# Stick-breaking attention: the strict causal mask moves from the score matmuls into the scan, and the shifted values are read from a scratch with one extra zero row

A Trainium2 kernel in raw Bass, reviewed for correctness before it was run.

## The reference

~~~python
import math
import jax, jax.numpy as jnp
from jax import lax
import numpy as np
D_MODEL = 1024
BATCH = 1
SEQ = 2048
DEPTH = 1
HEAD_DIM = 64
DIFF_V_DIM = 2 * HEAD_DIM
DIFF_HEADS = D_MODEL // (2 * DIFF_V_DIM)
SB_HEAD_DIM = HEAD_DIM
SB_HEADS = D_MODEL // (2 * SB_HEAD_DIM)
MIX_WIDTH = DIFF_HEADS * DIFF_V_DIM + SB_HEADS * SB_HEAD_DIM
DIFF_QK = DIFF_HEADS * 2 * HEAD_DIM
DIFF_V = DIFF_HEADS * DIFF_V_DIM
SB_QKV = SB_HEADS * SB_HEAD_DIM
IN_COLS = 2 * DIFF_QK + DIFF_V + 3 * SB_QKV
ROPE_DIM = HEAD_DIM // 4
ROPE_THETA = 500000.0
D_FF = ((8 * D_MODEL // 3 + 255) // 256) * 256
Q_BLOCK = 128
NORM_EPS = 1e-5
kernel_name = "hybrid_diffattn_stickbreaking_swiglu"
def rmsnorm(x, g, eps=NORM_EPS):
    xf = x.astype(jnp.float32)
    y = xf * lax.rsqrt(jnp.mean(xf * xf, axis=-1, keepdims=True) + eps)
    return (y * g.astype(jnp.float32)).astype(x.dtype)
def partial_rope(t, positions):
    half = ROPE_DIM // 2
    inv_freq = ROPE_THETA ** (-jnp.arange(half, dtype=jnp.float32) / half)
    ang = positions.astype(jnp.float32)[..., None] * inv_freq
    cos = jnp.cos(ang)[:, :, None, :]
    sin = jnp.sin(ang)[:, :, None, :]
    tf = t.astype(jnp.float32)
    x1, x2, rest = tf[..., :half], tf[..., half:ROPE_DIM], tf[..., ROPE_DIM:]
    return jnp.concatenate([x1 * cos - x2 * sin, x2 * cos + x1 * sin, rest], axis=-1)
def to_blocks(t):
    b, s = t.shape[:2]
    return t.reshape(b, s // Q_BLOCK, Q_BLOCK, *t.shape[2:]).swapaxes(0, 1)
def from_blocks(t):
    nb, b, qb = t.shape[:3]
    return t.swapaxes(0, 1).reshape(b, nb * qb, *t.shape[3:])
def differential_attention(q, k, v, lam):
    b, s = q.shape[:2]
    scale = HEAD_DIM ** -0.5
    key_idx = jnp.arange(s)
    def block(args):
        qb, i = args
        sc = jnp.einsum('bqhd,bkhd->bhqk', qb, k) * scale
        q_idx = i * Q_BLOCK + jnp.arange(Q_BLOCK)
        causal = key_idx[None, :] <= q_idx[:, None]
        sc = jnp.where(causal, sc, -jnp.inf)
        p = jax.nn.softmax(sc, axis=-1).reshape(b, DIFF_HEADS, 2, Q_BLOCK, s)
        a = p[:, :, 0] - lam * p[:, :, 1]
        return jnp.einsum('bhqk,bkhd->bqhd', a, v)
    out = lax.map(block, (to_blocks(q), jnp.arange(s // Q_BLOCK)))
    return from_blocks(out)
def stick_breaking_attention(q, k, v):
    b, s = q.shape[:2]
    scale = SB_HEAD_DIM ** -0.5
    key_idx = jnp.arange(s)
    def block(args):
        qb, i = args
        z = jnp.einsum('bqhd,bkhd->bhqk', qb, k) * scale
        q_idx = i * Q_BLOCK + jnp.arange(Q_BLOCK)
        strict = key_idx[None, :] < q_idx[:, None]
        log_beta = jax.nn.log_sigmoid(z)
        log_1mb = jnp.where(strict, jax.nn.log_sigmoid(-z), 0.0)
        later = lax.cumsum(log_1mb, axis=3, reverse=True) - log_1mb
        a = jnp.where(strict, jnp.exp(log_beta + later), 0.0)
        return jnp.einsum('bhqk,bkhd->bqhd', a, v)
    out = lax.map(block, (to_blocks(q), jnp.arange(s // Q_BLOCK)))
    return from_blocks(out)
def setup_inputs(seed: int = 0) -> dict:
    key = jax.random.key(seed)
    ks = jax.random.split(key, 18)
    f32 = jnp.float32
    def nrm(k, shape, scale):
        return jax.random.normal(k, shape, f32) * scale
    def gain(k, shape):
        return 1.0 + 0.02 * jax.random.normal(k, shape, f32)
    x = jax.random.normal(ks[0], (BATCH, SEQ, D_MODEL), f32)
    offset = jax.random.randint(ks[1], (BATCH, 1), 0, 1024, dtype=jnp.int32)
    positions = offset + jnp.arange(SEQ, dtype=jnp.int32)[None, :]
    return {
        "x": x,
        "positions": positions,
        "norm_attn_g": gain(ks[2], (DEPTH, D_MODEL)),
        "w_in": nrm(ks[3], (DEPTH, D_MODEL, IN_COLS), D_MODEL ** -0.5),
        "lambda_q1": nrm(ks[4], (DEPTH, HEAD_DIM), 0.1),
        "lambda_k1": nrm(ks[5], (DEPTH, HEAD_DIM), 0.1),
        "lambda_q2": nrm(ks[6], (DEPTH, HEAD_DIM), 0.1),
        "lambda_k2": nrm(ks[7], (DEPTH, HEAD_DIM), 0.1),
        "diff_subln_g": gain(ks[8], (DEPTH, DIFF_V_DIM)),
        "sb_norm_g": gain(ks[9], (DEPTH, SB_HEAD_DIM)),
        "w_out": nrm(ks[10], (DEPTH, MIX_WIDTH, D_MODEL), MIX_WIDTH ** -0.5),
        "norm_ffn_g": gain(ks[11], (DEPTH, D_MODEL)),
        "w_gate": nrm(ks[12], (DEPTH, D_MODEL, D_FF), D_MODEL ** -0.5),
        "w_up": nrm(ks[13], (DEPTH, D_MODEL, D_FF), D_MODEL ** -0.5),
        "w_down": nrm(ks[14], (DEPTH, D_FF, D_MODEL), D_FF ** -0.5),
        "final_norm_g": gain(ks[15], (D_MODEL,)),
    }
def reference(x, positions, norm_attn_g, w_in, lambda_q1, lambda_k1, lambda_q2, lambda_k2,
              diff_subln_g, sb_norm_g, w_out, norm_ffn_g, w_gate, w_up, w_down, final_norm_g):
    b, s, _ = x.shape
    f32 = jnp.float32
    for layer in range(DEPTH):
        lambda_init = 0.8 - 0.6 * math.exp(-0.3 * layer)
        h = rmsnorm(x, norm_attn_g[layer])
        proj = h @ w_in[layer]
        o1 = DIFF_QK
        o2 = o1 + DIFF_QK
        o3 = o2 + DIFF_V
        o4 = o3 + SB_QKV
        o5 = o4 + SB_QKV
        dq = proj[..., :o1].reshape(b, s, 2 * DIFF_HEADS, HEAD_DIM)
        dk = proj[..., o1:o2].reshape(b, s, 2 * DIFF_HEADS, HEAD_DIM)
        dv = proj[..., o2:o3].reshape(b, s, DIFF_HEADS, DIFF_V_DIM).astype(f32)
        dq = partial_rope(dq, positions)
        dk = partial_rope(dk, positions)
        lam = (jnp.exp(jnp.sum(lambda_q1[layer].astype(f32) * lambda_k1[layer].astype(f32)))
               - jnp.exp(jnp.sum(lambda_q2[layer].astype(f32) * lambda_k2[layer].astype(f32)))
               + lambda_init)
        d_out = differential_attention(dq, dk, dv, lam)
        d_out = rmsnorm(d_out, diff_subln_g[layer]) * (1.0 - lambda_init)
        d_out = d_out.reshape(b, s, DIFF_V).astype(x.dtype)
        sq = proj[..., o3:o4].reshape(b, s, SB_HEADS, SB_HEAD_DIM).astype(f32)
        sk = proj[..., o4:o5].reshape(b, s, SB_HEADS, SB_HEAD_DIM).astype(f32)
        sv = proj[..., o5:].reshape(b, s, SB_HEADS, SB_HEAD_DIM).astype(f32)
        s_out = stick_breaking_attention(sq, sk, sv)
        s_out = rmsnorm(s_out, sb_norm_g[layer]).reshape(b, s, SB_QKV).astype(x.dtype)
        mix = jnp.concatenate([d_out, s_out], axis=-1)
        x = x + mix @ w_out[layer]
        h2 = rmsnorm(x, norm_ffn_g[layer])
        x = x + (jax.nn.silu(h2 @ w_gate[layer]) * (h2 @ w_up[layer])) @ w_down[layer]
    return rmsnorm(x, final_norm_g)
_drawn_inputs = setup_inputs
def setup_inputs(seed=0):
    import zlib
    import numpy as np
    out = dict(_drawn_inputs(seed))
    spreads = {}
    factors = {'lambda_k1': 3.969,
     'lambda_q2': 4.241,
     'diff_subln_g': 5.965,
     'sb_norm_g': 4.571,
     'norm_ffn_g': 4.836,
     'final_norm_g': 2.862}
    for name, (base, spread) in spreads.items():
        noise = np.random.default_rng([zlib.crc32(name.encode()), seed]).standard_normal(out[name].shape)
        drawn = base * np.exp(spread * noise) if base else spread * noise
        out[name] = __import__('jax').numpy.asarray(drawn.astype(out[name].dtype))
    for name, factor in factors.items():
        out[name] = (out[name] * factor).astype(out[name].dtype)
    return out
~~~

## The kernel before

This version passed the check below.

Parts that the change does not touch are left out, as marked.

~~~python
import math
from contextlib import ExitStack
import numpy as np
import concourse.bass as bass
from concourse import mybir
F32 = mybir.dt.float32
F32R = mybir.dt.float32r
BF16 = mybir.dt.bfloat16
I32 = mybir.dt.int32
ALU = mybir.AluOpType
ACT = mybir.ActivationFunctionType
AX = mybir.AxisListType
ds = bass.ds
P = 128
SEQ = 2048
D_MODEL = 1024
HEAD_DIM = 64
D_FF = 2816
FT = D_FF // P
EPS = 1e-5
KC = D_MODEL // P
TOK_TILES = SEQ // P
BLK = 512
BLOCKS = SEQ // BLK
TPB = BLK // P
GROUP = 512
HEADS = GROUP // HEAD_DIM
QK_TILES = GROUP // P
COL = {"dq": 0, "dk": 512, "dv": 1024, "sq": 1536, "sk": 2048, "sv": 2560}
SCALE = HEAD_DIM ** -0.5
LAMBDA_INIT = 0.8 - 0.6 * math.exp(-0.3 * 0)
MAGIC = 1.5 * 2 ** 23
# ... lines 33 to 36 left out
TWO_PI = two_pi_parts()
def link(eng, sem, value, instruction):
    instruction.then_inc(sem, 1)
    eng.wait_ge(sem, value)
QK_ORDER = ["sq", "sk", "dq", "dk"]
TILES = len(QK_ORDER) * QK_TILES
FIRST_ROT = 2 * QK_TILES * BLOCKS
UNITS = TILES * BLOCKS
HALVES = 2 * TPB
TURNED = HEAD_DIM // 8
LINE = 512
FIRST_HALVES, SECOND_HALVES = slice(0, 2 * TURNED), slice(2 * TURNED, 4 * TURNED)
V_SPLITS = {UNITS - 7: (0,), UNITS - 6: (1,), UNITS - 5: (2,), UNITS - 4: (3,), UNITS - 3: (4,), UNITS - 2: (5, 6)}
SUM_OPS = 8
SUMS_EARLY = 120
SUMS_ALL = SUM_OPS * FT
def sum_step(pool, w_stream, sums_dram, sums_stored, n):
    def part_of(part, f):
        return w_stream[KC + 2 * f + part % 2, :, part // 2 * GROUP:(part // 2 + 1) * GROUP]
    add_parts(pool, sums_dram, sums_stored, n, FT, part_of)
def add_parts(pool, sums_dram, sums_stored, n, tiles, part_of):
    lane, op, group = n % 2, n // 2 % SUM_OPS, n // (2 * SUM_OPS)
    f, done = 2 * group + lane, SUM_OPS * group + op
# ... lines 60 to 71 left out
def phase_project(nc, D, sums_dram, sums_stored, ident, ident_bf, causal, strict, qk_scratch, v_scratch, H, first_free):
    ctx = ExitStack()
    with ctx:
        sem = lambda n: ctx.enter_context(nc.semaphore("p_" + n))
# ... lines 76 to 111 left out
        bank = [ctx.enter_context(nc.psum_tensor(f"p_ps{i}", [P, BLK], F32)) for i in range(BLOCKS)]
        turn_bank = [ctx.enter_context(nc.psum_tensor(f"p_turn{i}", [P, BLK], F32)) for i in range(4)]
# ... lines 114 to 141 left out
        def _(sp):
# ... lines 143 to 146 left out
            def store(o):
                n, b = unit_of(o)
                sp.wait_ge(unit_done, BLOCKS + o + 1)
                for part_no, src in ((0, out_hi), (1, out_lo)):
                    rows = qk_scratch[part_no, n * P:(n + 1) * P, b * BLK:(b + 1) * BLK]
                    sp.dma_start(rows.rearrange("(m y) t -> y m t", m=2), src[:, b, :].bitcast(F32)).then_inc(stored[b], 16)
            def swap(o):
                sp.wait_ge(raw_copied, o - FIRST_ROT + 1)
# ... lines 155 to 158 left out
                elif n >= 12:
                    sp.wait_ge(v_lo_split, n - 7)
                sp.dma_start(v_raw[v_slot(n)][:], D["w_v"][n // KC, n % KC]).then_inc(v_loaded[v_slot(n)], 16)
            def store_v(m):
                sp.wait_ge(v_copied, m + 1)
                group, t = divmod(m, TOK_TILES)
                sp.dma_start(v_scratch[group, t * P:(t + 1) * P, :], v_out[:, m % 2, :]).then_inc(v_stored[m % 2], 16)
            def load_x(b, half):
                part = slice(2 * half, 2 * half + 2)
                sp.dma_start(x_slot[b % 2][:, part, :], x_blocks[b][:, part, :]).then_inc(x_loaded[load_of(TPB * b + 2 * half)], 16)
            for t in range(TPB):
                sp.dma_start(x_slot[0][:, t, :], x_tiles[t]).then_inc(x_loaded[t], 16)
            load_w(0)
# ... lines 172 to 174 left out
            sp.dma_start(raw_causal[:, 0, :], D["causal"]).then_inc(causal_loaded, 16)
            sp.dma_start(raw_causal[:, 1, :], D["strict"]).then_inc(causal_loaded, 16)
            sp.wait_ge(turned, HALVES)
            for half in range(2):
# ... lines 179 to 192 left out
            for n in range(2, TILES):
                if n + 2 < TILES:
                    load_w(n + 2)
                if n == 2 * QK_TILES:
                    sp.wait_ge(pool_chain, 20 * 2)
                    for k in range(4):
                        load_v(k)
# ... lines 200 to 223 left out
            for i in range(2):
                sp.wait_ge(v_stored[i], 16 * (TOK_TILES // 2 + 1))
            load_values(sp, H["v_sb"][0], v_scratch, 0, H["values"][0])
            for a, b, done in ((INNER[1], LAST_TILE, "outer"), (0, INNER[0], "outer"), (INNER[0], INNER[1], "inner")):
# ... lines 228 to 231 left out
        def _(pool):
            step = [0]
            def chain(instruction):
                step[0] += 1
                link(pool, pool_chain, step[0], instruction)
# ... lines 237 to 247 left out
            pool.tensor_copy(causal[:], raw_causal[:, 0, :]).then_inc(masks_cast, 1)
            pool.tensor_copy(strict[:], raw_causal[:, 1, :]).then_inc(masks_cast, 1)
            pool.wait_ge(ident_loaded, 16)
            pool.tensor_copy(ident_bf[:], ident[:]).then_inc(masks_cast, 1)
            pool.wait_ge(masks_cast, 3)
            for g in range(4, 2 * BLOCKS):
# ... lines 254 to 275 left out
        def _(act):
# ... lines 277 to 328 left out
            def copy_v(m):
                act.wait_ge(v_projected, m + 1)
                if m >= 2:
                    act.wait_ge(v_stored[m % 2], 16 * (m // 2))
                act.activation(v_out[:, m % 2, :], bank[m % BLOCKS][:], ACT.Copy).then_inc(v_copied, 1)
            act.dma_start(g_row[:], D["g_attn"][0].partition_broadcast(P)).then_inc(g_loaded, 16)
            act.dma_start(ident[:], D["ident"]).then_inc(ident_loaded, 16)
# ... lines 336 to 359 left out
            for n in range(2, TILES):
                if n == 2 * QK_TILES:
                    act.wait_ge(pool_chain, 20 * 2)
                    act.activation(sinT[:], sinT[:], ACT.Sin).then_inc(table_ready, 1)
                    act.activation(cosT[:], cosT[:], ACT.Sin).then_inc(table_ready, 1)
# ... lines 365 to 385 left out
        def _(dve):
# ... lines 387 to 412 left out
            def rotated_lo(o):
# ... lines 414 to 417 left out
                dve.wait_ge(raw_copied, rot + 1)
                dve.tensor_tensor(turned_qk[slot], raw_qk[slot], cos, ALU.mult).then_inc(dve_chain, 1)
                dve.wait_ge(swapped[b % 2], 32 * (rot // 2 + 1))
                link(dve, dve_chain, rot * 2 + 2, dve.tensor_tensor(swapped_qk[slot], swapped_qk[slot], sin, ALU.mult))
                dve.tensor_tensor(turned_qk[slot], turned_qk[slot], swapped_qk[slot], ALU.add).then_inc(summed, 1)
                dve.wait_ge(summed, rot + 1)
                dve.wait_ge(stored[b], n * 32 + 32)
                dve.wait_ge(hi_out, o + 1)
                dve.tensor_tensor(out_lo[:, b, :], turned_qk[slot], out_hi[:, b, :].bitcast(F32), ALU.subtract).then_inc(unit_done, 1)
            def split_v(n):
                dve.wait_ge(v_hi_split, n + 1)
# ... lines 429 to 477 left out
        def _(pe):
# ... lines 479 to 509 left out
            for m in range(2 * TOK_TILES):
# ... lines 511 to 515 left out
                for c in range(KC):
                    if t == 0:
                        pe.wait_ge(v_lo_split, group * KC + c + 1)
                    for k, (h, w) in enumerate(((hT_hi, v_hi), (hT_lo, v_hi), (hT_hi, v_lo))):
                        mm = pe.matmul(bank[m % BLOCKS][:], h[t // TPB][:, c, t % TPB * P:(t % TPB + 1) * P], w[c][:], start=(c == 0 and k == 0),
# ... lines 521 to 524 left out
CHUNK = 1024
CHUNK_TILES = CHUNK // P
PAIRS_OF_MAPS = 8
DIFF_PAIRS = 4
COLS = 2 * HEAD_DIM
HALF_SEQ = SEQ // 2
LAST_TILE = (TOK_TILES - 1) * P
ROUNDS = [(TOK_TILES - 1, None)] + [(TOK_TILES - 2 - t, t) for t in range(CHUNK_TILES - 1)] + [(CHUNK_TILES - 1, None)]
DIFF_BANKS = [[0, 13, 14, 15], [1, 2, 11, 12], [3, 4, 9, 10], [5, 6, 7, 8]]
def place_of(banks, tile):
    return next((b, tiles.index(tile)) for b, tiles in enumerate(banks) if tile in tiles)
def runs_of(tiles):
    cuts = [0] + [n for n in range(1, len(tiles)) if tiles[n] != tiles[n - 1] + 1] + [len(tiles)]
    return [(a, tiles[a], b - a) for a, b in zip(cuts, cuts[1:])]
# ... lines 539 to 549 left out
INNER = (4 * P, 11 * P)
TOP_BYTES = (2 * SEQ + TOK_TILES * COLS + 2 * 2 * P) * 4
def first_pair(nc, ctx, first_free):
# ... lines 553 to 557 left out
    H = dict(base=base, free=base - 4 * 2 * GROUP, k_st=[k], v_sb=[v], q_last=[q], q_main=[main])
    for name in ("late_keys", "early_keys", "values", "outer", "inner", "v_stored"):
        H[name] = [ctx.enter_context(nc.semaphore(f"h_{name}{s}")) for s in range(2)]
    return H
def rows_of(p):
    rows = (p % DIFF_PAIRS) * COLS
    return (2 * GROUP + rows, 3 * GROUP + rows, rows) if p < DIFF_PAIRS else (rows, GROUP + rows, rows)
# ... lines 565 to 571 left out
def load_keys(sp, k, qk_scratch, p, a, b, done):
    row = rows_of(p)[1]
    for part in range(2):
        sp.dma_start(k[part * HEAD_DIM:(part + 1) * HEAD_DIM, :, a:b].bitcast(F32),
                     qk_scratch[part, row:row + COLS, a:b].rearrange("(m r) t -> r m t", r=HEAD_DIM))\
          .then_inc(done, 16)
def load_shifted(sp, v, v_scratch, p, done):
    first = rows_of(p)[2]
    rows = v_scratch[p // DIFF_PAIRS, :, first:first + COLS].rearrange("(k p) n -> p k n", p=P)
    sp.dma_start(v[1:P], rows[0:P - 1]).then_inc(done, 16)
    sp.dma_start(v[0:1, 1:TOK_TILES, :], rows[P - 1:P, 0:TOK_TILES - 1, :]).then_inc(done, 16)
def load_values(sp, v, v_scratch, p, done):
    first = rows_of(p)[2]
    sp.dma_start(v[:], v_scratch[p // DIFF_PAIRS, :, first:first + COLS].rearrange("(k p) n -> p k n", p=P))\
      .then_inc(done, 16)
def score_matmuls(pe, z, query, k, m, segs, mask=None):
    for bank in range(2):
        for seg in segs:
            a, b = max(seg["at"], 4 * bank), min(seg["at"] + seg["tiles"], 4 * bank + 4)
            if a >= b:
                continue
# ... lines 593 to 599 left out
def attention_programs(nc, ctx, qk_scratch, v_scratch, lambdas_dram, g_mix_dram, g_mix, ident, ident_bf, causal, strict,
                    mix_scratch, H, F, ffn_inputs):
    memory = ExitStack()
    with memory:
        sb = lambda n, s, d=F32: memory.enter_context(nc.sbuf_tensor(n, s, d))
        sem = lambda n: ctx.enter_context(nc.semaphore(n))
# ... lines 606 to 609 left out
        q_last = H["q_last"] + [sb("h_qlast1", [P, 2, 2, P], F32R)]
        late_keys, early_keys, values = H["late_keys"], H["early_keys"], H["values"]
        work = [sb(f"h_work{k}", [P, CHUNK]) for k in range(4)]
        more = sb("h_more", [P, 6 * CHUNK + P])
        attn_t = [sb(f"h_attn_t{u}", [P, CHUNK]) for u in range(2)]
        heads_out = [sb(f"h_out{s}", [P, TOK_TILES, COLS]) for s in range(2)]
        squares = sb("h_squares", [P, HEADS, HEAD_DIM])
        junk = sb("h_junk", [P, 2, COLS])
        zero, minus_one = sb("h_zero", [P, 1]), sb("h_minusone", [P, 1])
        sumsq, var, rstd, exponent = (sb(f"h_{n}", [P, TOK_TILES]) for n in ("sumsq", "var", "rstd", "exponent"))
        s_sumsq, s_var, s_rstd = (sb(f"h_s{n}", [P, HEADS]) for n in ("sumsq", "var", "rstd"))
        neg_max = [sb(f"h_negmax{r}", [P, 6]) for r in range(2)]
        row_sum = [sb(f"h_sum{r}", [P, 4]) for r in range(2)]
        both = [sb(f"h_both{r}", [P, 4]) for r in range(2)]
        neg_all, shift, weight = sb("h_negall", [P, 2]), sb("h_shift", [P, 4]), sb("h_weight", [P, 4])
# ... lines 625 to 628 left out
        sb("h_pad", [P, (-nc.sbuf_base % LINE) // 4])
        attn_t += [sb(f"h_attn_t{u}", [P, CHUNK]) for u in (2, 3)]
        lifted = [sb(f"h_lifted{s}", [P, GROUP]) for s in range(2)]
        v_step = [sb("h_vstep0", [P, TOK_TILES, COLS])]
        assert nc.sbuf_base <= H["free"]
        probs = [[w[:] for w in work], [more[:, k * CHUNK:(k + 1) * CHUNK] for k in range(4)]]
        behind_probs = 4 * CHUNK + P
        attn = [more[:, behind_probs + u * CHUNK:behind_probs + (u + 1) * CHUNK] for u in range(2)]
        gated = [more[:, k * CHUNK:(k + 1) * CHUNK] for k in (2, 3)]
        v_step.append(more[:, behind_probs:behind_probs + TOK_TILES * COLS].rearrange("p (t n) -> p t n", n=COLS))
        ring = [memory.enter_context(nc.psum_tensor(f"h_z{s}", [P, CHUNK], F32)) for s in range(3)]
        o_bank = [memory.enter_context(nc.psum_tensor(f"h_o{s}", [P, GROUP], F32)) for s in range(2)]
        outer, inner = H["outer"], H["inner"]
        stored = [sem(f"h_stored{s}") for s in range(2)]
        names = ["scored", "maxed", "exped", "shifted", "weighed", "scaled", "combined",
                 "transposed", "evacuated", "applied", "lambda_loaded", "lambda_ready", "lambda_chain", "g_loaded",
                 "squared", "pool_chain", "normed", "least", "summed", "inverted"]
        D = {n: sem(f"h_d_{n}") for n in names}
        names = ["scored", "gated", "scanned", "transposed", "stepped", "evacuated", "applied", "zero_ready",
                 "lifted", "laid", "summed", "norm_chain", "normed", "g_ready"]
        S = {n: sem(f"h_s_{n}") for n in names}
# ... lines 650 to 667 left out
        owner = {R["first_unit"] + u: (R, u) for R in rounds for u in range(R["units"])}
        def query_of(s):
            return lambda m, part, tile: q_last[s][:, m, part, :] if tile == TOK_TILES - 1 \
                else q_main[s][:, m, part, tile * P:(tile + 1) * P]
# ... lines 672 to 689 left out
        for i in range(len(pieces) + 1):
# ... lines 691 to 695 left out
            for m in range(2):
                if i:
                    slot = m if i < 3 else place % 3 if i < len(pieces) else 2
                    turned_in[2 * (i - 1) + m], held_by[slot] = (slot, held_by[slot]), ("evacuated", 2 * (i - 1) + m + 1)
                    place += 1
        def stepped_at(p):
            return diff_units + 1 + pieces_through(p - 2) + 6 if p > DIFF_PAIRS else units_through(p - 2) + 11
        LAG = 4
        TAIL = LAG + 1
        def schedule(diff, breaking, after=lambda now: None):
            def between(i):
                if i >= 0:
                    breaking(i)
            for j in range(diff_units + TAIL):
                diff(j, lambda: between(j - diff_units - 1))
                after(j)
# ... lines 712 to 721 left out
        def sync(sp, ahead, behind):
            def load(p):
                s = p % 2
                load_queries(sp, q_last[s], qk_scratch, p, LAST_TILE, SEQ, 0, late_keys[s])
                load_keys(sp, k_st[s], qk_scratch, p, HALF_SEQ, SEQ, late_keys[s])
                load_keys(sp, k_st[s], qk_scratch, p, 0, HALF_SEQ, early_keys[s])
                load_queries(sp, q_main[s], qk_scratch, p, INNER[1], LAST_TILE, INNER[1], outer[s])
                load_queries(sp, q_main[s], qk_scratch, p, 0, INNER[0], 0, outer[s])
                load_values(sp, v_sb[s], v_scratch, p, values[s])
                if p >= DIFF_PAIRS:
                    load_shifted(sp, v_step[s], v_scratch, p, values[s])
                load_queries(sp, q_main[s], qk_scratch, p, INNER[0], INNER[1], INNER[0], inner[s])
            def store(p):
                if p < DIFF_PAIRS:
                    sp.wait_ge(D["normed"], 4 * (p + 1))
                else:
                    sp.wait_ge(S["normed"], 4 * (p - DIFF_PAIRS + 1))
                sp.dma_start(mix_scratch[:, p * COLS:(p + 1) * COLS].rearrange("(t p) n -> p t n", p=P), heads_out[p % 2][:])\
                  .then_inc(stored[p % 2], 16)
            sp.dma_start(lambdas[:], lambdas_dram).then_inc(D["lambda_loaded"], 16)
            sp.dma_start(g_mix[:], g_mix_dram).then_inc(D["g_loaded"], 16)
            load(1)
            for p in range(PAIRS_OF_MAPS):
                if p < DIFF_PAIRS:
                    sp.wait_ge(D["applied"], units_through(p))
                else:
                    sp.wait_ge(S["applied"], pieces_through(p))
                if p + 2 == DIFF_PAIRS:
                    for i in range(2):
                        sp.wait_ge(H["v_stored"][i], 16 * TOK_TILES)
                if p + 2 < PAIRS_OF_MAPS:
                    load(p + 2)
                elif p == PAIRS_OF_MAPS - 2:
                    load_ahead(sp, F, *ffn_inputs)
                else:
                    ahead()
# ... lines 758 to 765 left out
        def tensor(pe, ahead, last_lay=False):
            def scores(R, k):
# ... lines 768 to 778 left out
                score_matmuls(pe, ring[t["z"]], query_of(s), k_st[s], t["m"], t["segs"], (ident_bf, causal))\
                    .then_inc(D["scored"], 1)
            def turn(R, u):
                t = unit(R, u)
# ... lines 783 to 787 left out
            def apply(R, u):
                t, s = unit(R, u), R["p"] % 2
                if R["r"] == 0 and u == 0:
                    pe.wait_ge(values[s], 16 * (R["p"] // 2 + 1))
                pe.wait_ge(D["evacuated"], t["a"] + 1)
                for seg in t["segs"]:
# ... lines 794 to 815 left out
            def stick_scores(t, m):
# ... lines 817 to 823 left out
                if m == 0 and t["c"] == 0 and t["r"] == 5:
                    pe.wait_ge(inner[s], 64 * use)
                slot, holder = scores_in[e]
                if holder is None:
                    pe.wait_ge(D["exped"], diff_steps)
                else:
                    pe.wait_ge(S[holder[0]], holder[1])
                score_matmuls(pe, ring[slot], query_of(s), k_st[s], m, t["segs"], (ident_bf, strict)).then_inc(S["scored"], 1)
            def stick_turn(step):
                e = step["e"]
                slot, holder = turned_in[e]
                pe.wait_ge(S["scanned"], e + 1)
                if holder is None:
                    pe.wait_ge(D["evacuated"], diff_units)
                else:
                    pe.wait_ge(S[holder[0]], holder[1])
# ... lines 840 to 842 left out
            def stick_apply(t):
                s = t["p"] % 2
                if t["r"] == 0 and t["c"] == 0:
                    pe.wait_ge(S["stepped"], t["p"] - DIFF_PAIRS + 1)
                pe.wait_ge(S["evacuated"], t["steps"][1] + 1)
                for seg in t["segs"]:
# ... lines 849 to 887 left out
        def scalar(act, ahead, behind, last_settle=False):
# ... lines 889 to 900 left out
            def evacuate(R, u):
                t = unit(R, u)
                act.wait_ge(D["transposed"], t["a"] + 1)
                if t["a"] >= 2:
                    act.wait_ge(D["applied"], t["a"] - 1)
                act.activation(attn_t[t["buf"]][:], ring[2][:], ACT.Copy).then_inc(D["evacuated"], 1)
            def copy_bank(use, out, at, tiles, dim, p):
                if p >= 2:
                    act.wait_ge(stored[p % 2], 16 * (p // 2))
# ... lines 910 to 934 left out
            def gate(e):
                act.wait_ge(S["scored"], e + 1)
                if e == 0:
                    act.preload_act_table_set("sigmoid_and_others")
                if e >= 2:
                    act.wait_ge(S["scanned"], e - 1)
                act.activation(gated[e % 2][:], ring[scores_in[e][0]][:], ACT.Sigmoid, scale=-1.0).then_inc(S["gated"], 1)
            def stick_evacuate(step):
                e = step["e"]
                act.wait_ge(S["transposed"], e + 1)
                if e == 0:
                    act.wait_ge(S["zero_ready"], 2)
                if e >= 4:
                    act.wait_ge(S["applied"], e // 2 - 1)
                elif e >= 2:
                    act.wait_ge(D["applied"], diff_units)
                act.activation(attn_t[step["buf"]][:], ring[turned_in[e][0]][:], ACT.Identity, bias=minus_one[:]).then_inc(S["evacuated"], 1)
            def lift(t):
                act.wait_ge(S["applied"], t["i"] + 1)
# ... lines 954 to 1001 left out
        def vector(dve, ahead):
            by_map = lambda t: t[:].rearrange("p (m c) -> p m c", c=2)
            wide = lambda t: t.unsqueeze(2).to_broadcast([P, 2, 2])
            def maximum(R, k):
                t = step(R, k)
                dve.wait_ge(D["scored"], t["g"] + 1)
                for seg in t["segs"]:
                    col = stat(seg, t["m"], t["c"])
# ... lines 1010 to 1012 left out
            def lowest(R):
                least = neg_max[R["set"]]
                dve.wait_ge(D["maxed"], R["first_step"] + 4)
                dve.tensor_tensor(neg_all[:], least[:, 0:4:2], least[:, 1:4:2], ALU.min).then_inc(D["least"], 1)
            def invert(R):
                sums = both[R["set"]]
# ... lines 1019 to 1072 left out
            def scan(e, t):
                m, held = e % 2, work[sticks[e]["slot"]]
                dve.wait_ge(S["gated"], e + 1)
                if e >= 4:
                    dve.wait_ge(S["transposed"], e - 3)
                for seg in t["segs"]:
                    begin = 1.0
                    if not seg["opens"]:
                        begin = work[sticks[e - 2]["slot"]][:, 0:1]
                        dve.wait_ge(S["scanned"], e - 1)
                    done = dve.tensor_tensor_scan(held[:, cols_of(seg)][:, ::-1], gated[m][:, cols_of(seg)][:, ::-1],
                                                  zero[:].to_broadcast([P, seg["tiles"] * P]), begin, ALU.mult, ALU.add)
                done.then_inc(S["scanned"], 1)
            def sum_squares(t):
                dve.wait_ge(o_copied, t["use"] + 1)
                if closed_by(t["use"]):
                    dve.wait_ge(S["normed"], closed_by(t["use"]))
                dve.tensor_reduce(s_sumsq[:], squares[:], AX.X, ALU.add).then_inc(S["summed"], 1)
            def breaking(i):
                cur, closed = piece_at(i), closing_at(i - 4)
                if i == 0:
                    dve.memset(minus_one[:], -1.0).then_inc(S["zero_ready"], 1)
                    link(dve, S["zero_ready"], 2, dve.memset(zero[:], 0.0))
                if cur is not None:
                    for e in cur["steps"]:
                        scan(e, cur)
                if closed is not None:
                    sum_squares(closed)
            def after(now):
# ... lines 1102 to 1105 left out
        def gpsimd(pool, another_sum):
            links = [0]
            def chain(instruction):
                links[0] += 1
                link(pool, D["pool_chain"], links[0], instruction)
            by_map = lambda t: t.rearrange("p (m c) -> p m c", c=2)
            wide = lambda t: t.unsqueeze(2).to_broadcast([P, 2, 2])
            def shifts(R):
                pool.wait_ge(D["least"], R["twos"] + 1)
                pool.tensor_tensor(by_map(shift[:]), wide(neg_all[:]), by_map(neg_max[R["set"]][:, 0:4]), ALU.subtract)\
                    .then_inc(D["shifted"], 1)
# ... lines 1117 to 1145 left out
            def normalize(p, quarter):
                own = slice(4 * quarter, 4 * quarter + 4)
                part = heads_out[p % 2][:, own, :]
                pool.wait_ge(D["squared"], TOK_TILES * p + 4 * quarter + 4)
                chain(pool.tensor_scalar(var[:, own], sumsq[:, own], 1.0 / COLS, EPS, ALU.mult, ALU.add))
                chain(pool.tensor_tensor(rstd[:, own], var[:, own], exponent[:, own], ALU.pow))
                pool.tensor_tensor(part, part, rstd[:, own].unsqueeze(2).to_broadcast([P, 4, COLS]), ALU.mult)\
                    .then_inc(D["normed"], 1)
            def step_values(p):
                s = p % 2
                pool.wait_ge(values[s], 16 * DIFF_PAIRS // 2 + 48 * (p // 2 - DIFF_PAIRS // 2 + 1))
                chain(pool.memset(v_step[s][0:1, 0, :], 0.0))
                pool.tensor_tensor(v_step[s][:], v_step[s][:], v_sb[s][:], ALU.subtract).then_inc(S["stepped"], 1)
            def normalize_bank(t):
                closed = closed_by(t["use"])
                pool.wait_ge(S["summed"], closed + 1)
                link(pool, S["norm_chain"], 2 * closed + 1,
                     pool.tensor_scalar(s_var[:], s_sumsq[:], 1.0 / HEAD_DIM, EPS, ALU.mult, ALU.add))
                link(pool, S["norm_chain"], 2 * closed + 2,
                     pool.tensor_tensor(s_rstd[:], s_var[:], exponent[:, 0:HEADS], ALU.pow))
                for first, tile, n in runs_of(DIFF_BANKS[t["closes"]]):
# ... lines 1167 to 1174 left out
            def after(now):
# ... lines 1176 to 1181 left out
                for p in range(DIFF_PAIRS, PAIRS_OF_MAPS):
                    if stepped_at(p) == now:
                        step_values(p)
                if now == diff_units + TAIL:
                    pool.wait_ge(D["g_loaded"], 16)
                    pool.tensor_scalar(g_mix[:, 0:DIFF_PAIRS], g_mix[:, 0:DIFF_PAIRS], 1.0 - LAMBDA_INIT, 1.0, ALU.mult, ALU.mult)\
                        .then_inc(S["g_ready"], 1)
            chain(pool.memset(exponent[:], -0.5))
            schedule(diff, breaking, after)
            normalize_bank(pieces[-1])
        return dict(sync=sync, tensor=tensor, scalar=scalar, vector=vector, gpsimd=gpsimd, o_copied=o_copied, last_heads=heads_out[1],
                    normed=S["normed"], banks=4 * DIFF_PAIRS, uses=4 * PAIRS_OF_MAPS, scanned=S["scanned"], steps=len(sticks), g_ready=S["g_ready"])
HALF = D_MODEL // 2
SIDE = BLK // 2
OUT_ITEMS = KC
DOWN_ITEMS = FT // 2
PRODUCTS = 7
RING = 7
STAGES = 3
PIECES = 4
PEELED = 6
OUT_UNITS = 2 * OUT_ITEMS
GATE_UNITS = PRODUCTS * FT
PAIRS_OF_BLOCKS = BLOCKS // 2
RUN = FT // 2
DOWN_UNITS = PRODUCTS * RUN
OPERANDS = ["a11", "s2", "s1", "s3", "a12", "a22", "s4"]
SHIFT = 192
DENT = 64
PREPARED = ["a11", "s3", "a12", "s1", "s2", "a22", "s4"]
SPLIT_AT = {"a11": 2, "s3": 3, "a12": 6, "s1": 7, "s2": 8, "a22": 10, "s4": 11}
SUMS = ["s3", "s1", "s2", "s4"]
SUM_AT = {"s3": 1, "s1": 4, "s2": 5, "s4": 9}
DOWN = ["a11", "a12", "a22", "s3", "s1", "s2", "s4"]
FINISHED = [0, 1, 3, 2]
SEGMENTS = [("out", 0, 0, OUT_UNITS), ("out", 1, 0, OUT_UNITS), ("gate", 0, 0, GATE_UNITS), ("out", 2, 0, OUT_UNITS),
            ("gate", 1, 0, GATE_UNITS), ("down", 0, 0, 3 * RUN), ("out", 3, 0, OUT_UNITS), ("down", 0, 3 * RUN, 2 * RUN),
            ("gate", 2, 0, GATE_UNITS), ("down", 0, 5 * RUN, 2 * RUN), ("gate", 3, 0, GATE_UNITS), ("down", 1, 0, DOWN_UNITS)]
BEGINS = [0]
for segment in SEGMENTS:
    BEGINS.append(BEGINS[-1] + segment[3])
TOTAL = BEGINS[-1]
# ... lines 1224 to 1233 left out
GATE_BANK = [0, 4, 0, 0]
OUT_BANK = [(0, 4), (0, 4), (4, 0), (0, 4)]
H2_BANK = [4, 0, 4, 4]
MIX_BANK = [0, 0, 0, 4]
# ... lines 1238 to 1249 left out
def acts_through(b, stored):
    return 32 * (RUN * b + stored + 1)
def pieces_through(g):
    return 16 * (g // PIECES + 1)
def lane_tiles(lane):
# ... lines 1255 to 1261 left out
MIX_AHEAD = D_MODEL - COLS
FENCE_BYTES = 4 * 2 * 2 * LAST_TILE
def ahead_buffers(nc, ctx, H, low):
# ... lines 1265 to 1280 left out
    F = dict(x_in=at("xin", [P, TPB, D_MODEL], keys), junk=at("junk", [P, HALF], junk),
             natural=at("natural", [P, TPB, D_MODEL], low), g_ffn=at("gffn", [P, KC], small),
             w_loaded=[ctx.enter_context(nc.semaphore(f"f_w_loaded{s}")) for s in range(RING)])
# ... lines 1284 to 1318 left out
    F.update({n: ctx.enter_context(nc.semaphore("f_" + n)) for n in ("consts", "mix_loaded", "x_loaded")})
# ... lines 1320 to 1329 left out
def ffn_programs(nc, ctx, F, A, x, mix_scratch, w_stream, sums_dram, sums_stored, down_sums, down_stored, act_dram, combined,
# ... lines 1331 to 1333 left out
    with memory:
        sem = lambda n: ctx.enter_context(nc.semaphore(n))
# ... lines 1336 to 1345 left out
        bank = [memory.enter_context(nc.psum_tensor(f"f_ps{i}", [P, BLK], F32)) for i in range(8)]
# ... lines 1347 to 1351 left out
        S = {n: sem(f"f_{n}") for n in names}
# ... lines 1353 to 1487 left out
        def gpsimd(pool):
# ... lines 1489 to 1491 left out
            def power_tiles(which):
                for t in range(TPB):
                    col = slice(t, t + 1)
                    pool.wait_ge(S["var2"], last + t + 1)
                    pool.tensor_tensor(rstd[which][:, col], var[which][:, col], exponent[:, col], ALU.pow)\
                        .then_inc(S["powered2"], 1)
            pool.memset(exponent[:], -0.5).then_inc(S["pool_chain"], 1)
            pool.wait_ge(S["pool_chain"], 1)
            moved = [0, 0]
            def add_up(to, source, plus=True, alone=False):
# ... lines 1502 to 1551 left out
            power_tiles(1)
        def split_hi(act, ring, need, turn):
            act.wait_ge(w_loaded[ring], turn)
            if need is not None:
                act.wait_ge(S["multiplied"], need)
            act.activation(w_hi[ring][:], w_raw[ring][:], ACT.Copy).then_inc(S["hi_split"], 1)
        def plain_hi(act, u):
            split_hi(act, u % RING, u - RING + 1 if u >= RING else None, 16 * (u // RING + 1))
        def split_lo(dve, ring, number):
            dve.wait_ge(S["hi_split"], number)
            dve.tensor_tensor(w_lo[ring][:], w_raw[ring][:], w_hi[ring][:].bitcast(F32), ALU.subtract).then_inc(S["lo_split"], 1)
        def plain_lo(dve, u):
            split_lo(dve, u % RING, u + 1)
# ... lines 1565 to 1571 left out
        def scalar(act, first_turns=False, last_settle=None):
            squares, junk_use = [0, 0], [None]
            def square(which, b, half, tiles):
                for t in tiles:
                    act.wait_ge(S[f"x{which + 1}_half"], x_count(which, b, half, t))
# ... lines 1577 to 1608 left out
            def stage(q, n):
                g = stage_of(q, n)
                act.wait_ge(pieces_loaded[g % PIECES], pieces_through(g))
                if g >= STAGES:
                    act.wait_ge(S["multiplied"], stage_unit(g - STAGES) + 1)
# ... lines 1614 to 1617 left out
            def gate_tile(b, pair, e, extra=None, opening=False, closing=False):
                tile, u = tile_of(b, pair, e), unit_at(b, pair, e)
                first_bank = bank[(upper if e else lower)(b)]
                for i in range(PRODUCTS):
                    act.wait_ge(S["multiplied"], u + i + 1)
                    if i == 0:
                        if opening:
                            act.wait_ge(S["side_lo"], PRODUCTS * (b + 1))
                        if not opening or b:
                            act.wait_ge(S["added"], tile * 7 - 2)
                        act.activation(first[:], first_bank[:, 0:SIDE], ACT.Copy).then_inc(S["first_copied"], 1)
                    if i == 6:
                        if not opening or b:
# ... lines 1631 to 1732 left out
        def vector(dve, last_sum):
# ... lines 1734 to 1795 left out
            def scale_out(b, t):
                held = x_sum[b][:, t, :]
                dve.wait_ge(S["consts"], 32)
                dve.scalar_tensor_tensor(out=held, in0=held, scalar=rstd[1][:, t:t + 1], in1=g_final[:], op0=ALU.mult,
                                         op1=ALU.mult).then_inc(S["final"], 1)
            def scale_tiles(which, b, tiles):
                dve.wait_ge(S[f"powered{which + 1}"], (FINISHED.index(b) if which else b) + 1)
                for t in tiles:
# ... lines 1804 to 1852 left out
            def gate_lo(b, pair, e, i):
                split_lo(dve, (gate_unit(b) + i) % RING, unit_at(b, pair, e) + i + 1)
            def product(tile, slot, earlier, minus):
                if earlier is not None:
                    dve.wait_ge(act_stored[slot], earlier)
                dve.wait_ge(S["silued"], tile + 1)
                dve.wait_ge(S["added"], tile * 7 + 7)
# ... lines 1860 to 2212 left out
            for p in range(PRODUCTS):
                down(1, p)
        return dict(sync=sync, tensor=tensor, scalar=scalar, vector=vector, gpsimd=gpsimd, sync_ahead=sync_ahead,
                    sync_behind=sync_behind, scalar_ahead=scalar_ahead, vector_ahead=vector_ahead)
def build_program(nc, D, out):
    qk_scratch = nc.dram_tensor("qk_scratch", [2, len(QK_ORDER) * GROUP, SEQ], F32).ap()
    v_scratch = nc.dram_tensor("v_scratch", [2, SEQ, GROUP], F32).ap()
    mix_scratch = nc.dram_tensor("mix_scratch", [SEQ, D_MODEL], F32).ap()
    ctx = ExitStack()
    with ctx:
        sb = lambda n, s, d=F32: ctx.enter_context(nc.sbuf_tensor(n, s, d))
        ident = sb("ident_sb", [P, P])
        ident_bf, causal, strict = (sb(n, [P, P], BF16) for n in ("ident_bf", "causal", "strict"))
        g_mix = sb("g_mix", [P, KC])
        pad = sb("pad", [P, (-nc.sbuf_base % LINE) // 4])
        first_free = nc.sbuf_base
        sums_dram = nc.dram_tensor("sums_scratch", [4, FT, P, GROUP], F32).ap()
        sums_stored = [ctx.enter_context(nc.semaphore(f"sums_stored{i}")) for i in range(2)]
        H = first_pair(nc, ctx, first_free)
        phase_project(nc, D, sums_dram, sums_stored, ident, ident_bf, causal, strict, qk_scratch, v_scratch, H, first_free)
        assert nc.sbuf_base == first_free
        F = ahead_buffers(nc, ctx, H, first_free)
        A = attention_programs(nc, ctx, qk_scratch, v_scratch, D["lambdas"].partition_broadcast(P), D["g_mix"], g_mix, ident,
# ... lines 2236 to 2238 left out
        down_sums = nc.dram_tensor("down_sums", [4, RUN, P, HALF], F32).ap()
        act_dram = nc.dram_tensor("act_scratch", [BLOCKS, FT, P, BLK], F32).ap()
        combined = nc.dram_tensor("combined_acts", [PAIRS_OF_BLOCKS, 4, RUN, P, BLK], F32).ap()
        down_stored = [ctx.enter_context(nc.semaphore(f"down_stored{i}")) for i in range(2)]
        M = ffn_programs(nc, ctx, F, A, D["x"], mix_scratch, D["w_stream"], sums_dram,
# ... lines 2244 to 2266 left out
def host_arrays(x, positions, norm_attn_g, w_in, lambda_q1, lambda_k1, lambda_q2, lambda_k2, diff_subln_g,
# ... lines 2268 to 2285 left out
    return dict(
        x=x[0], positions=positions, g_attn=norm_attn_g, w_qk=w_qk, w_v=w_v, w_stream=w_stream,
        lambdas=np.concatenate([lambda_q1, lambda_k1, lambda_q2, lambda_k2]),
        g_mix=np.concatenate([np.tile(diff_subln_g[0], DIFF_PAIRS), np.tile(sb_norm_g[0], HEADS)]).reshape(KC, P).T,
# ... lines 2290 to 2293 left out
def kernel(**inputs):
# ... lines 2295 to 2298 left out
    dram = {n: nc.dram_tensor("in_" + n, a.shape, mybir.dt.from_np(a.dtype), kind="ExternalInput").ap() for n, a in arrays.items()}
    out = nc.dram_tensor("out", [SEQ, D_MODEL], F32, kind="ExternalOutput").ap()
# ... lines 2301 to 2304 left out
~~~

## The change

The change takes the strict-mask matmuls off TensorE. The stick-breaking scan now takes the running product's maximum with a mask that is one on forbidden keys and zero elsewhere, so the product stays at one until the first allowed key. The value scratch gains a leading row, zeroed for the stick-breaking group, so the values shifted by one token arrive as one full 128-partition DMA instead of two partial ones plus a memset. The GpSimd subtraction that forms the value steps is moved later in the schedule to match.

~~~diff
--- before.py
+++ after.py
@@ -161,9 +161,9 @@
                 sp.dma_start(v_raw[v_slot(n)][:], D["w_v"][n // KC, n % KC]).then_inc(v_loaded[v_slot(n)], 16)
             def store_v(m):
                 sp.wait_ge(v_copied, m + 1)
                 group, t = divmod(m, TOK_TILES)
-                sp.dma_start(v_scratch[group, t * P:(t + 1) * P, :], v_out[:, m % 2, :]).then_inc(v_stored[m % 2], 16)
+                sp.dma_start(v_scratch[group, t * P + 1:(t + 1) * P + 1, :], v_out[:, m % 2, :]).then_inc(v_stored[m % 2], 16)
             def load_x(b, half):
                 part = slice(2 * half, 2 * half + 2)
                 sp.dma_start(x_slot[b % 2][:, part, :], x_blocks[b][:, part, :]).then_inc(x_loaded[load_of(TPB * b + 2 * half)], 16)
             for t in range(TPB):
@@ -574,16 +574,11 @@
     for part in range(2):
         sp.dma_start(k[part * HEAD_DIM:(part + 1) * HEAD_DIM, :, a:b].bitcast(F32),
                      qk_scratch[part, row:row + COLS, a:b].rearrange("(m r) t -> r m t", r=HEAD_DIM))\
           .then_inc(done, 16)
-def load_shifted(sp, v, v_scratch, p, done):
+def load_values(sp, v, v_scratch, p, done, above=0):
     first = rows_of(p)[2]
-    rows = v_scratch[p // DIFF_PAIRS, :, first:first + COLS].rearrange("(k p) n -> p k n", p=P)
-    sp.dma_start(v[1:P], rows[0:P - 1]).then_inc(done, 16)
-    sp.dma_start(v[0:1, 1:TOK_TILES, :], rows[P - 1:P, 0:TOK_TILES - 1, :]).then_inc(done, 16)
-def load_values(sp, v, v_scratch, p, done):
-    first = rows_of(p)[2]
-    sp.dma_start(v[:], v_scratch[p // DIFF_PAIRS, :, first:first + COLS].rearrange("(k p) n -> p k n", p=P))\
+    sp.dma_start(v[:], v_scratch[p // DIFF_PAIRS, 1 - above:SEQ + 1 - above, first:first + COLS].rearrange("(k p) n -> p k n", p=P))\
       .then_inc(done, 16)
 def score_matmuls(pe, z, query, k, m, segs, mask=None):
     for bank in range(2):
         for seg in segs:
@@ -614,8 +609,9 @@
         attn_t = [sb(f"h_attn_t{u}", [P, CHUNK]) for u in range(2)]
         heads_out = [sb(f"h_out{s}", [P, TOK_TILES, COLS]) for s in range(2)]
         squares = sb("h_squares", [P, HEADS, HEAD_DIM])
         junk = sb("h_junk", [P, 2, COLS])
+        no_value = sb("h_novalue", [P, GROUP // P])
         zero, minus_one = sb("h_zero", [P, 1]), sb("h_minusone", [P, 1])
         sumsq, var, rstd, exponent = (sb(f"h_{n}", [P, TOK_TILES]) for n in ("sumsq", "var", "rstd", "exponent"))
         s_sumsq, s_var, s_rstd = (sb(f"h_s{n}", [P, HEADS]) for n in ("sumsq", "var", "rstd"))
         neg_max = [sb(f"h_negmax{r}", [P, 6]) for r in range(2)]
@@ -633,8 +629,9 @@
         assert nc.sbuf_base <= H["free"]
         probs = [[w[:] for w in work], [more[:, k * CHUNK:(k + 1) * CHUNK] for k in range(4)]]
         behind_probs = 4 * CHUNK + P
         attn = [more[:, behind_probs + u * CHUNK:behind_probs + (u + 1) * CHUNK] for u in range(2)]
+        masked = more[:, 0:CHUNK]
         gated = [more[:, k * CHUNK:(k + 1) * CHUNK] for k in (2, 3)]
         v_step.append(more[:, behind_probs:behind_probs + TOK_TILES * COLS].rearrange("p (t n) -> p t n", n=COLS))
         ring = [memory.enter_context(nc.psum_tensor(f"h_z{s}", [P, CHUNK], F32)) for s in range(3)]
         o_bank = [memory.enter_context(nc.psum_tensor(f"h_o{s}", [P, GROUP], F32)) for s in range(2)]
@@ -698,9 +695,9 @@
                     slot = m if i < 3 else place % 3 if i < len(pieces) else 2
                     turned_in[2 * (i - 1) + m], held_by[slot] = (slot, held_by[slot]), ("evacuated", 2 * (i - 1) + m + 1)
                     place += 1
         def stepped_at(p):
-            return diff_units + 1 + pieces_through(p - 2) + 6 if p > DIFF_PAIRS else units_through(p - 2) + 11
+            return diff_units + pieces_through(p - 1) if p > DIFF_PAIRS else diff_units - 3
         LAG = 4
         TAIL = LAG + 1
         def schedule(diff, breaking, after=lambda now: None):
             def between(i):
@@ -728,9 +725,9 @@
                 load_queries(sp, q_main[s], qk_scratch, p, INNER[1], LAST_TILE, INNER[1], outer[s])
                 load_queries(sp, q_main[s], qk_scratch, p, 0, INNER[0], 0, outer[s])
                 load_values(sp, v_sb[s], v_scratch, p, values[s])
                 if p >= DIFF_PAIRS:
-                    load_shifted(sp, v_step[s], v_scratch, p, values[s])
+                    load_values(sp, v_step[s], v_scratch, p, values[s], above=1)
                 load_queries(sp, q_main[s], qk_scratch, p, INNER[0], INNER[1], INNER[0], inner[s])
             def store(p):
                 if p < DIFF_PAIRS:
                     sp.wait_ge(D["normed"], 4 * (p + 1))
@@ -740,16 +737,18 @@
                   .then_inc(stored[p % 2], 16)
             sp.dma_start(lambdas[:], lambdas_dram).then_inc(D["lambda_loaded"], 16)
             sp.dma_start(g_mix[:], g_mix_dram).then_inc(D["g_loaded"], 16)
             load(1)
+            sp.wait_ge(D["pool_chain"], 2)
+            sp.dma_start(v_scratch[1, 0, :].rearrange("(p n) -> p n", p=P), no_value[:]).then_inc(H["v_stored"][0], 16)
             for p in range(PAIRS_OF_MAPS):
                 if p < DIFF_PAIRS:
                     sp.wait_ge(D["applied"], units_through(p))
                 else:
                     sp.wait_ge(S["applied"], pieces_through(p))
                 if p + 2 == DIFF_PAIRS:
                     for i in range(2):
-                        sp.wait_ge(H["v_stored"][i], 16 * TOK_TILES)
+                        sp.wait_ge(H["v_stored"][i], 16 * (TOK_TILES + 1 - i))
                 if p + 2 < PAIRS_OF_MAPS:
                     load(p + 2)
                 elif p == PAIRS_OF_MAPS - 2:
                     load_ahead(sp, F, *ffn_inputs)
@@ -827,9 +826,9 @@
                 if holder is None:
                     pe.wait_ge(D["exped"], diff_steps)
                 else:
                     pe.wait_ge(S[holder[0]], holder[1])
-                score_matmuls(pe, ring[slot], query_of(s), k_st[s], m, t["segs"], (ident_bf, strict)).then_inc(S["scored"], 1)
+                score_matmuls(pe, ring[slot], query_of(s), k_st[s], m, t["segs"]).then_inc(S["scored"], 1)
             def stick_turn(step):
                 e = step["e"]
                 slot, holder = turned_in[e]
                 pe.wait_ge(S["scanned"], e + 1)
@@ -1075,14 +1074,16 @@
                 dve.wait_ge(S["gated"], e + 1)
                 if e >= 4:
                     dve.wait_ge(S["transposed"], e - 3)
                 for seg in t["segs"]:
-                    begin = 1.0
+                    begin, least = 1.0, zero[:].to_broadcast([P, seg["tiles"] * P])
+                    if seg["opens"]:
+                        least = masked[:, CHUNK - seg["tiles"] * P:]
                     if not seg["opens"]:
                         begin = work[sticks[e - 2]["slot"]][:, 0:1]
                         dve.wait_ge(S["scanned"], e - 1)
                     done = dve.tensor_tensor_scan(held[:, cols_of(seg)][:, ::-1], gated[m][:, cols_of(seg)][:, ::-1],
-                                                  zero[:].to_broadcast([P, seg["tiles"] * P]), begin, ALU.mult, ALU.add)
+                                                  least[:, ::-1], begin, ALU.mult, ALU.max)
                 done.then_inc(S["scanned"], 1)
             def sum_squares(t):
                 dve.wait_ge(o_copied, t["use"] + 1)
                 if closed_by(t["use"]):
@@ -1091,9 +1092,12 @@
             def breaking(i):
                 cur, closed = piece_at(i), closing_at(i - 4)
                 if i == 0:
                     dve.memset(minus_one[:], -1.0).then_inc(S["zero_ready"], 1)
-                    link(dve, S["zero_ready"], 2, dve.memset(zero[:], 0.0))
+                    dve.memset(zero[:], 0.0).then_inc(S["zero_ready"], 1)
+                    dve.memset(masked[:, 0:CHUNK - P], 0.0).then_inc(S["zero_ready"], 1)
+                    dve.tensor_scalar(masked[:, CHUNK - P:], strict[:], -1.0, -1.0, ALU.max, ALU.mult).then_inc(S["zero_ready"], 1)
+                    dve.wait_ge(S["zero_ready"], 4)
                 if cur is not None:
                     for e in cur["steps"]:
                         scan(e, cur)
                 if closed is not None:
@@ -1152,10 +1156,9 @@
                 pool.tensor_tensor(part, part, rstd[:, own].unsqueeze(2).to_broadcast([P, 4, COLS]), ALU.mult)\
                     .then_inc(D["normed"], 1)
             def step_values(p):
                 s = p % 2
-                pool.wait_ge(values[s], 16 * DIFF_PAIRS // 2 + 48 * (p // 2 - DIFF_PAIRS // 2 + 1))
-                chain(pool.memset(v_step[s][0:1, 0, :], 0.0))
+                pool.wait_ge(values[s], 16 * DIFF_PAIRS // 2 + 32 * (p // 2 - DIFF_PAIRS // 2 + 1))
                 pool.tensor_tensor(v_step[s][:], v_step[s][:], v_sb[s][:], ALU.subtract).then_inc(S["stepped"], 1)
             def normalize_bank(t):
                 closed = closed_by(t["use"])
                 pool.wait_ge(S["summed"], closed + 1)
@@ -1186,8 +1189,9 @@
                     pool.wait_ge(D["g_loaded"], 16)
                     pool.tensor_scalar(g_mix[:, 0:DIFF_PAIRS], g_mix[:, 0:DIFF_PAIRS], 1.0 - LAMBDA_INIT, 1.0, ALU.mult, ALU.mult)\
                         .then_inc(S["g_ready"], 1)
             chain(pool.memset(exponent[:], -0.5))
+            chain(pool.memset(no_value[:], 0.0))
             schedule(diff, breaking, after)
             normalize_bank(pieces[-1])
         return dict(sync=sync, tensor=tensor, scalar=scalar, vector=vector, gpsimd=gpsimd, o_copied=o_copied, last_heads=heads_out[1],
                     normed=S["normed"], banks=4 * DIFF_PAIRS, uses=4 * PAIRS_OF_MAPS, scanned=S["scanned"], steps=len(sticks), g_ready=S["g_ready"])
@@ -2215,9 +2219,9 @@
         return dict(sync=sync, tensor=tensor, scalar=scalar, vector=vector, gpsimd=gpsimd, sync_ahead=sync_ahead,
                     sync_behind=sync_behind, scalar_ahead=scalar_ahead, vector_ahead=vector_ahead)
 def build_program(nc, D, out):
     qk_scratch = nc.dram_tensor("qk_scratch", [2, len(QK_ORDER) * GROUP, SEQ], F32).ap()
-    v_scratch = nc.dram_tensor("v_scratch", [2, SEQ, GROUP], F32).ap()
+    v_scratch = nc.dram_tensor("v_scratch", [2, SEQ + 1, GROUP], F32).ap()
     mix_scratch = nc.dram_tensor("mix_scratch", [SEQ, D_MODEL], F32).ap()
     ctx = ExitStack()
     with ctx:
         sb = lambda n, s, d=F32: ctx.enter_context(nc.sbuf_tensor(n, s, d))
~~~

## The check

The check is the build for the chip, then a run in the instruction-level simulator with its race detector on. The run must end, and the outputs must be finite and agree with the reference within bounds. The ways it can end:

A. it passes
B. a data race: two accesses to the same memory (SBUF, PSUM or DRAM) that nothing orders, a PSUM bank conflict among them
C. a semaphore race: a wait that different increments can meet, or an increment or clear that is not ordered with a wait and can change what the wait sees
D. deadlock or hang: instructions wait on each other for ever, whether the build finds the cycle, the simulator stops, or the run times out
E. NaN or inf turns up in an output or on the way
F. wrong values: finite, but they differ from the reference by more than the check allows
G. a read of memory that was never written or still holds another tile's data, or an access out of bounds
H. the build refuses the kernel: no space, an operand or instruction that the hardware rules do not allow, or a check of the builder such as low-precision accumulation
I. the chip stops the program with an error

## The review, before the run

**Mask algebra: safe.** The scan was `gated * state + 0` on masked scores. It is now `max(gated * state, least)`.
- `tensor_scalar(masked[:, CHUNK - P:], strict[:], -1.0, -1.0, ALU.max, ALU.mult)` turns a large negative mask entry into 1 and a zero into -0.0.
- The state starts at 1.0 and the sigmoid is at most about 1, so forbidden keys keep the state at 1. Elsewhere the maximum with zero changes nothing.
- An opening segment ends in its diagonal tile. `masked[:, CHUNK - seg["tiles"] * P:]` puts the strict tile there, and both operands are reversed alike.
- A continuing segment reads a stride-0 zero, which is unchanged by reversal.
- `score_matmuls` already has `mask=None`. Its accumulation flags in that case are in omitted lines.

**Value scratch: safe.**
- `store_v` writes rows 1 to 2048 of each group, and the tensor has 2049 rows.
- `above=0` reads 1:2049 and `above=1` reads 0:2048. Only pairs 4 to 7 use the latter, all in group 1, so the unwritten row 0 of group 0 is never read.
- The zero row is 128 × 4 = 512 elements on both sides of the DMA.

**`v_stored`: safe.**
- There are 16 stores per semaphore, plus the zero row on semaphore 0. That gives 272 and 256, which is what `16 * (TOK_TILES + 1 - i)` waits for before `load(4)`.
- The largest earlier wait is `copy_v(30)` at 240. It precedes `store_v(30)` through `v_copied`, and SP issues the zero row after that store, so the new increment cannot satisfy an older wait.

**`values`: safe.** Pairs 0 and 2 give 32, pair 4 gives 64 and pair 6 gives 96. The wait gives 32 + 32·1 and 32 + 32·2. The odd side is the same.

**`pool_chain`: safe.** The two memsets are linked, so SP's wait for 2 covers `no_value`. GpSimd needs nothing from SP to reach them.

**`zero_ready`: safe.** ScalarE still waits for 2, which covers `minus_one`, the first of four in-order increments. VectorE waits for 4 before any scan.

**Schedule of `step_values`: no cycle found.**
- With 17 units per pair, pair 4 steps at 65 and its loads are released by `applied` 51.
- Pairs 5 to 7 step after the previous pair's last piece. `load(p)` needs pair p-2 applied, and the first `stick_apply` of pair p comes later in program order.
- `v_step[1]` overlays `attn`, but `load(5)` waits for every differential unit to be applied.

**SBUF space: probably safe.** `no_value` adds 16 bytes ahead of `h_pad`, which normally absorbs them. `assert nc.sbuf_base <= H["free"]` guards the rest.

**Least trusted: `masked = more[:, 0:CHUNK]`.** This is also `probs[1][0]`.
- Four pairs of nine rounds make 36. If sets alternate by round, the last round (unit 67) is in set 1 and uses its first two buffers. The choice of buffers 2 and 3 for `gated` fits that.
- VectorE overwrites `masked` in `breaking(0)`, called from `diff(diff_units + 1)`, with no new wait on `exped`, `scaled` or `combined`.
- The overlay holds if VectorE has by then combined unit 67, that is with a lag of two and ahead of the callback. Program order then protects its read, and the wait for the scaled operand covers the other engines.
- If the combine lags three or four, the memset destroys live probabilities. It would also race if another engine still reads them.
- The combine's place is in omitted lines. `LAG = 4` and keeping the third ring slot out of early turns leave little slack.
- In favour of the overlay, `scan(0)` reuses `work` in the same step without an explicit wait for the combine, so the code already leans on VectorE's order here. GpSimd's reuse of `rstd` across pairs shows that same-engine write-after-read by program order is already relied on.

The counts and layouts all close with numbers. The overlay is the one point that the visible lines do not close, and it keeps a large share for a race or for wrong values.

Chances: A 0.50, B 0.23, C 0.03, D 0.03, E 0.01, F 0.14, G 0.02, H 0.04, I 0.00.

Forecast: A

## The result

The version failed with a data race.

~~~text
RaceCondition: Single-core race (core 0)
WRITE(h_more) without proper synchronization with prior op READ(h_more) which is DVE instruction #608, but this WRITE is only synchronized with DVE instructions through #607.
Prior Instruction I-14050 : DVE TensorScalarPtr wait:S[h_d_transposed]>=66 out=[dt.float32@h_more_set+5248:[[6272, 128], [1, 1024]]] in=[dt.float32@h_more_set:[[6272, 128], [1, 1024]], dt.float32@h_inverse_set+2:[[4, 128], [1, 1]], dt.float32@h_more_set+1024:[[6272, 128], [1, 1024]]] op0=AluOpType.mult reverse0=False op1=AluOpType.add reverse1=False apply_transpose=False is_tensor_scalar_addr=False is_scalar_tensor_tensor=True is_tensor_tensor_scan=False negate_second_output=False  update:S[h_d_combined]++1
Current Instruction I-14053 : DVE Memset out=[dt.float32@h_more_set:[[6272, 128], [1, 896]]] mode=Const constant=0  update:S[h_s_zero_ready]++1
~~~

## The repair

A later version passed the same check. Against the failing version:

~~~diff
--- before.py
+++ after.py
@@ -1088,18 +1088,19 @@
                 dve.wait_ge(o_copied, t["use"] + 1)
                 if closed_by(t["use"]):
                     dve.wait_ge(S["normed"], closed_by(t["use"]))
                 dve.tensor_reduce(s_sumsq[:], squares[:], AX.X, ALU.add).then_inc(S["summed"], 1)
             def breaking(i):
                 cur, closed = piece_at(i), closing_at(i - 4)
                 if i == 0:
                     dve.memset(minus_one[:], -1.0).then_inc(S["zero_ready"], 1)
                     dve.memset(zero[:], 0.0).then_inc(S["zero_ready"], 1)
+                    dve.wait_ge(D["combined"], diff_units)
                     dve.memset(masked[:, 0:CHUNK - P], 0.0).then_inc(S["zero_ready"], 1)
                     dve.tensor_scalar(masked[:, CHUNK - P:], strict[:], -1.0, -1.0, ALU.max, ALU.mult).then_inc(S["zero_ready"], 1)
                     dve.wait_ge(S["zero_ready"], 4)
                 if cur is not None:
                     for e in cur["steps"]:
                         scan(e, cur)
                 if closed is not None:
                     sum_squares(closed)
             def after(now):
~~~

## Why

The fault is a write-after-read on one engine with no completion wait between the two. The change places the mask in a buffer that the last differential unit still reads:

`masked = more[:, 0:CHUNK]`

That is the same memory as `probs[1][0]`, since `probs` takes `more[:, k * CHUNK:(k + 1) * CHUNK]` with k = 0.

The tool message identifies both parties by offsets. A row of `h_more` is 6 · 1024 + 128 = 6272 elements.
- The prior instruction writes at +5248. `behind_probs` is 4 · 1024 + 128 = 4224, and 4224 + 1024 = 5248, so its output is `attn[1]`.
- Its `h_more` inputs are at 0 and at +1024, which are `probs[1][0]` and `probs[1][1]`. It increments `h_d_combined`, so it is a combine.
- The current instruction is a memset of 896 columns from offset 0. `CHUNK - P` is 896, so it is `dve.memset(masked[:, 0:CHUNK - P], 0.0)`.

The unit can be inferred. `ROUNDS` gives 2 + 7 · 2 + 1 = 17 units per pair, hence 68 over four pairs. A wait for 66 transposes with two `attn` buffers fits unit 67, the last. The combine's own line is left out, so this is an inference, though the repair's `diff_units` agrees.

VectorE therefore issues the last combine (#608), then `breaking(0)`: the memsets of `minus_one`, `zero` and `masked`. None of these waits for the combine or for anything after it. The tool reports that the write "is only synchronized with DVE instructions through #607". Issue order on VectorE did not count as ordering in this check.

The edit also moved a wait that had stood in the right place. The old text was `link(dve, S["zero_ready"], 2, dve.memset(zero[:], 0.0))`, and `link` waits at once for the instruction it tags. By the message's wording ("through #607"), a wait on a VectorE instruction covers those before it. The old link thus appears to have ordered the combine before everything that followed. The change drops that link and waits only at `dve.wait_ge(S["zero_ready"], 4)`, after both writes to `masked`. The scans stay behind a wait, but the two mask writes do not.

The repair adds one line before the first mask write:

`dve.wait_ge(D["combined"], diff_units)`

The last combine increments that semaphore at completion, so its reads are over before either write. The `tensor_scalar` on `masked[:, CHUNK - P:]`, which also lies inside the combine's first input, is covered too. The wait cannot block for ever, because the combine stands earlier in the same engine's program. This is a cure, because it waits for the very instruction that reads the buffer. It is the only change, so the new scratch row, the shifted loads, the semaphore counts, `step_values` and the `max` scan did not need to change.

Restoring the link on the `zero` memset before the mask writes should also order them, by the same reading of the message (not run). Which instruction #607 is, and which earlier wait covered it, is not settled.

## On a chip

Harm on a chip looks unlikely but is not shown: the combine is issued first, two one-column memsets follow before the mask is written, and in the message's access patterns the combine's reads and the mask memset's writes both step upward from the lowest column. The Trainium skill's page "VectorE: DVE Perf Modes" says that the DRAIN does not make a same-engine read-after-write safe, and that one intervening op removed the stale reads it measured. It reports no such measurement for a write after a read, so this rests on the code and an inference.

## The review in hindsight

The review picked the right buffer, the right memset and the right reader. It noted "no new wait on `exped`, `scaled` or `combined`", and left the point open for want of the combine's line, but for the case in which the combine comes first it relied on "Program order then protects its read". The combine did come first, as the review hoped, and the check still failed.

Two supports for that step were not checked. The first was "`scan(0)` reuses `work` in the same step without an explicit wait for the combine". Yet the removed line of the diff, `link(dve, S["zero_ready"], 2, ...)`, is a VectorE wait on a VectorE instruction issued after `breaking(0)` begins, and every scan comes after it. In the new text `dve.wait_ge(S["zero_ready"], 4)` plays that part for the scans. The first is gone from the new text, and the second comes after the mask writes.

The second was that "GpSimd's reuse of `rstd` across pairs" relies on program order. In `normalize`, the write to `rstd` directly follows `chain(pool.tensor_scalar(var[:, own], ...))`. `chain` calls `link`, which waits for an instruction issued after the earlier read.

The printed code waits between dependent same-engine steps in many places, as in `dve.wait_ge(S["scanned"], e - 1)` before a scan that continues one. That habit was some evidence that the detector asks for such waits, though this example is a read after a write. The 0.23 given to B should have been the larger share.

## What to carry to other kernels

When a buffer is laid over one that an earlier phase reads, find the last reader on each engine, and any DMA that reads it, and look for a completion wait between each of them and every new write, even if both run on one engine, where an explicit drain between the two serves too. Issue order on VectorE did not satisfy the race detector here. When a wait is moved below newly added instructions, list what it used to order and check each new instruction that now stands before it. Before citing existing code as proof that a wait is unnecessary, look for a wait on a later instruction of the same engine that may already do the ordering.
